# A change to a kernel

A Trainium2 kernel in raw Bass. Each change is traced through the code before it is run; then its result is given, and at the end why.

## The inputs

From the reference program:

~~~python
D_MODEL = 1024
BATCH = 1
SEQ = 128
DEPTH = 2
DEC_BATCH = 1
DEC_SEQ = 512
PAST_LEN = 128
GRID_W = 64
N_MIXERS = 2
N_ATTN_LAYERS = (DEPTH + N_MIXERS - 1) // N_MIXERS
N_POOL_LAYERS = DEPTH // N_MIXERS
N_HEADS = 8
N_KV_HEADS = 2
HEAD_DIM = 128
GROUP = N_HEADS // N_KV_HEADS
QKV_DIM = (N_HEADS + 2 * N_KV_HEADS) * HEAD_DIM
ROPE_AXIS_DIM = HEAD_DIM // 2
ROPE_THETA = 10000.0
Q_BLOCK = 128
POOL_WINDOWS = (2, 4, 8, 16)
N_POOL_GROUPS = 4
POOL_GROUP_DIM = D_MODEL // N_POOL_GROUPS
PEER_HEADS = 8
PEER_N_KEYS = 128
PEER_N_EXPERTS = PEER_N_KEYS * PEER_N_KEYS
PEER_TOPK = 16
PEER_QUERY_DIM = 256
PEER_HALF = PEER_QUERY_DIM // 2
PEER_BLOCK = 128
EPS = 1e-6
kernel_name = "hybrid_dit_gqa_pool_peer_step"
_drawn_inputs = setup_inputs
def setup_inputs(seed: int = 0) -> dict:
    key = jax.random.key(seed)
    ks = jax.random.split(key, 24)
    f32 = jnp.float32
    nrm = lambda k, shp: jax.random.normal(k, shp, f32)
    return {
        "x_prompt": nrm(ks[0], (BATCH, SEQ, D_MODEL)),
        "x_sample": nrm(ks[1], (DEC_BATCH, DEC_SEQ, D_MODEL)),
        "cache_k": nrm(ks[2], (DEC_BATCH, N_ATTN_LAYERS, PAST_LEN, N_KV_HEADS, HEAD_DIM)),
        "cache_v": nrm(ks[3], (DEC_BATCH, N_ATTN_LAYERS, PAST_LEN, N_KV_HEADS, HEAD_DIM)),
        "c": nrm(ks[4], (DEC_BATCH, D_MODEL)),
        "c_ctx": nrm(ks[5], (D_MODEL,)),
        "ada_w": nrm(ks[6], (DEPTH, D_MODEL, 6 * D_MODEL)) * (0.5 * D_MODEL ** -0.5),
        "ada_b": nrm(ks[7], (DEPTH, 6 * D_MODEL)) * 0.02,
        "norm_mix_g": 1.0 + 0.1 * nrm(ks[8], (DEPTH, D_MODEL)),
        "norm_ffn_g": 1.0 + 0.1 * nrm(ks[9], (DEPTH, D_MODEL)),
        "final_norm_g": 1.0 + 0.1 * nrm(ks[10], (D_MODEL,)),
        "attn_w_qkv": nrm(ks[11], (N_ATTN_LAYERS, D_MODEL, QKV_DIM)) * D_MODEL ** -0.5,
        "attn_q_norm_g": 1.0 + 0.1 * nrm(ks[12], (N_ATTN_LAYERS, HEAD_DIM)),
        "attn_k_norm_g": 1.0 + 0.1 * nrm(ks[13], (N_ATTN_LAYERS, HEAD_DIM)),
        "attn_w_o": nrm(ks[14], (N_ATTN_LAYERS, N_HEADS * HEAD_DIM, D_MODEL)) * (N_HEADS * HEAD_DIM) ** -0.5,
        "pool_w": nrm(ks[15], (N_POOL_LAYERS, N_POOL_GROUPS, POOL_GROUP_DIM, POOL_GROUP_DIM)) * POOL_GROUP_DIM ** -0.5,
        "pool_scale": 1.0 + 0.1 * nrm(ks[16], (N_POOL_LAYERS, D_MODEL)),
        "peer_wq": nrm(ks[17], (DEPTH, D_MODEL, PEER_HEADS * PEER_QUERY_DIM)) * D_MODEL ** -0.5,
        "peer_keys": nrm(ks[18], (DEPTH, PEER_HEADS, 2, PEER_N_KEYS, PEER_HALF)) * PEER_HALF ** -0.5,
        "peer_u": nrm(ks[19], (DEPTH, PEER_N_EXPERTS, D_MODEL)) * D_MODEL ** -0.5,
        "peer_v": nrm(ks[20], (DEPTH, PEER_N_EXPERTS, D_MODEL)),
    }
def setup_inputs(seed=0):
    import zlib
    import numpy as np
    out = dict(_drawn_inputs(seed))
    spreads = {}
    factors = {'attn_q_norm_g': 2.679}
    for name, (base, spread) in spreads.items():
        noise = np.random.default_rng([zlib.crc32(name.encode()), seed]).standard_normal(out[name].shape)
        drawn = base * np.exp(spread * noise) if base else spread * noise
        out[name] = __import__('jax').numpy.asarray(drawn.astype(out[name].dtype))
    for name, factor in factors.items():
        out[name] = (out[name] * factor).astype(out[name].dtype)
    return out
~~~

## The kernel

This version passes the check below. Parts that the changes do not touch are left out, as marked.

~~~python
from contextlib import ExitStack
import numpy as np
import concourse.bass as bass
from concourse import mybir
ALU = mybir.AluOpType
ACT = mybir.ActivationFunctionType
AX = mybir.AxisListType
F32 = mybir.dt.float32
U32 = mybir.dt.uint32
P = 128
D = 1024
K = D // P
DEPTH = 2
TS, TP = 512, 128
T = TS + TP
TILES = T // P
SEGS = ((0, TS), (TS, T))
NH, NKV, HD = 8, 2, 128
KT = (P + TS) // P
SCALE = HD ** -0.5
# ... lines 21 to 26 left out
NCAND = CANDS - 1
# ... lines 28 to 32 left out
PW = PAD + TS + 2 * PAD + TP + PAD
PSEG = ((PAD, PAD + TS), (3 * PAD + TS, 3 * PAD + T))
LOWEST = -3.0e38
GT = 2
DT = TILES - GT
TD = DT * P
NG = GT * P
# ... lines 40 to 43 left out
ROWS = NG // ITERS
# ... lines 45 to 52 left out
TH = T // 2
# ... lines 54 to 77 left out
def order_of_units():
    def norm(i):
        return [(("norm", i), "A"), (("ntok", i), "A"), (("nrow", i), "A")]
    def ada(some, i):
        return ([(("ada",) + some[i], "A")] if i < len(some) else []) + ([(("adat",) + some[i - 1], "A")] if i else [])
    first = lambda kind, j: ((kind,) + ADA_FIRST[j], "M")
    o = [first("ada", 0), first("ada", 1), first("adat", 0), (("norm", 0), "A"), first("ada", 2), (("ntok", 0), "A"),
         first("adat", 1), first("ada", 3), (("nrow", 0), "N"), first("adat", 2), first("adat", 3)]
    o += [(("proj", NH), "A"), (("proj", NH + 1), "A"), (("hsum", NH), "A"), (("v", 0), "A"), (("hsum", NH + 1), "A")]
    o += [(("v", t), "A") for t in range(1, TILES)]
    for h in range(NH):
        o.append((("proj", h), "A"))
# ... lines 90 to 93 left out
        o += [(("rot", NH + i), "D") for i in range(NKV)] if h == 0 else [(("rot", h - 1), "D")]
    o += [(("qsum", 1), "M"), (("rot", NH - 1), "D"), (("qtok", 1), "M")]
    n_att = NH * TILES
    for n in range(n_att + 3):
        if n < n_att:
            o.append((("score", n), "A"))
# ... lines 100 to 103 left out
        if n >= 3 and (n - 3) % TILES == TILES - 1:
            o.append((("pv", (n - 3) // TILES), "M"))
        if 2 <= n < n_att + 2:
            o.append((("pt", n - 2), "T"))
# ... lines 108 to 147 left out
def build(nc, ins, outs):
# ... lines 149 to 151 left out
    A, Dn, Tn, Mn, Nn = {}, {}, {}, {}, {}
    BEFORE, R, R_END = {}, {}, {}
    for name, cls in ORDER:
        if cls == "X":
            BEFORE[name[1]] = len(A)
# ... lines 157 to 161 left out
        table = {"A": A, "D": Dn, "T": Tn, "M": Mn, "N": Nn}[cls]
# ... lines 163 to 188 left out
    CN = {c[0]: n for n, c in enumerate(chunks)}
    for unit, first_use in SHARED.items():
        CN[unit] = CN[first_use]
    with ExitStack() as ctx:
        def sb(name, shape, dt=F32, where=None):
            return (where or ctx).enter_context(nc.sbuf_tensor(name, shape, dt))
        def sem(name):
            return ctx.enter_context(nc.semaphore(name))
        bankA = [ctx.enter_context(nc.psum_tensor(f"bankA{i}", [P, 1024], F32)) for i in range(2)]
        bankD = [ctx.enter_context(nc.psum_tensor(f"bankD{i}", [P, 1024], F32)) for i in range(2)]
        gates_d = nc.dram_tensor("gates_scratch", [TD // TB, P, NKEY, TB], F32).ap()
        xT = sb("xT", [P, K, T])
        with ExitStack() as plain:
            hT = sb("hT", [P, K, T], where=plain)
        hlo = sb("hlo", [P, K, T], F32R)
        small = sb("small", [P, N_SMALL])
        const = sb("const", [P, N_CONST])
        epsb = sb("epsb", [P, 1])
        rstd = sb("rstd", [P, TILES])
        cs = sb("cs", [P, K, CW])
        mod = sb("mod", [P, DEPTH, 6, K, 2])
# ... lines 210 to 216 stand in the diff
        ident = const[:, C_ID:C_ID + P]
        ones = const[:, C_ONE:C_ONE + P]
        rotp = const[:, C_ROT:C_ROT + P]
        iota = const[:, C_IO:C_IO + P]
        fold = const[:, C_SEL:C_SEL + 2]
        first_of = const[:, C_TH:C_TH + TOPK]
        with ExitStack() as front:
            std = sb("std", [P, T], where=front)
            keys = sb("keys", [P, HP, NKEY], where=front)
            adar = sb("adar", [P, 2, CH], where=front)
            wch = sb("wch", [P, 2, K * CH], where=front)
            with ExitStack() as att:
                trig = sb("trig", [P, 2, TS], where=att)
                kA = sb("kA", [P, NKV, KT * P], where=att)
                kP = sb("kP", [P, NKV, P], where=att)
                vA = sb("vA", [P, KT, NKV * HD], where=att)
                vP = sb("vP", [P, NKV * HD], where=att)
                PTp = sb("PTp", [P, 2, P], where=att)
                prob = sb("prob", [P, 2, KT * P], where=att)
                with ExitStack() as plain:
                    headw = sb("headw", [P, 10 * T], where=plain)
                headr = sb("headr", [P, 10 * T], F32R, where=att)
                rq = sb("rq", [P, 2, TILES * QG], where=att)
                rqn = sb("rqn", [P, 2, TILES * QG], where=att)
                ropes = sb("ropes", [P, 2, TS], where=att)
                smx = sb("smx", [P, 2, 4], where=att)
                with ExitStack() as wide:
                    qT = sb("qT", [P, HP, T], where=wide)
                    sq = sb("sq", [P, K, T], where=wide)
                qTr = sb("qTr", [P, HP, T], F32R, where=att)
                hhi = sb("hhi", [P, K, T], F32R, where=att)
            QT, OT = qT[:, 0:NH, :], qT[:, NH:2 * NH, :]
            rows_of = lambda i, n: headw[:, i * T:(i + n) * T].rearrange("p (b t) -> p b t", t=T)
            qraw, hsq, hstd, qn = rows_of(0, 2), rows_of(2, QG), rows_of(2 + QG, 2), rows_of(4 + QG, 2)
            ohi, olo = qTr[:, 0:NH, :], qTr[:, NH:2 * NH, :]
            def split_pair(flat, b):
                pair = flat[:, b * 2 * D:(b + 1) * 2 * D]
                return pair[:, 0:D], pair[:, D:2 * D]
# ... lines 255 to 261 stand in the diff
                mask = sb("mask", [P, 2, HALF, TOPK, TOPK], where=rt)
                sc = sb("sc", [P, SCR, 4, NKEY], where=rt)
                sc2 = sb("sc2", [P, 8, NKEY], where=rt)
                cand = sb("cand", [P, HALF, CANDS], where=rt)
                cand2 = sb("cand2", [P, HALF, CANDS], where=rt)
                top = sb("top", [P, 2, HALF, TOPK], where=rt)
                topi = sb("topi", [P, 2, HALF, TOPK], U32, where=rt)
                topf = sb("topf", [P, 2, HALF, TOPK], where=rt)
                csv = sb("csv", [P, HALF, TOPK], where=rt)
                csi = sb("csi", [P, HALF, TOPK], U32, where=rt)
                pick = sb("pick", [P, 3, HALF * TOPK], U32, where=rt)
                low4 = sb("low4", [P, 1], U32, where=rt)
                i12 = sb("i12", [P, 2, 2, PH * TOPK], where=rt)
                gt = sb("gt", [P, 2, PH * TOPK], where=rt)
                pickT = sb("pickT", [P, 3, P], where=rt)
                qtok = sb("qtok", [P, CH], where=rt)
                qTt = sb("qTt", [P, CH], where=rt)
            with ExitStack() as pl:
                pads = sb("pads", [P, K, PW], where=pl)
                win2 = sb("win2", [P, 2, 2, PW], where=pl)
                adap = sb("adap", [P, len(ADA_POOL) - 1, K * CH], where=pl)
            with ExitStack() as dn:
# ... lines 284 to 303 left out
        own = [A[("nrow", 2 * L + 1)] % 2 for L in range(DEPTH)]
# ... lines 305 to 307 left out
        htok_bank = [[bankA[own[L]], bankD[1]] for L in range(DEPTH)]
        iotap = bankD[0][:, 512:512 + P]
        gsum = bankD[0][:, 512 + P:512 + P + PH]
        gpeak = bankD[0][:, 512 + P + PH:512 + P + PH + HALF]
        ytok = uraw[:, :, :].rearrange("p s d -> p (s d)")[:, 0:DT * D].rearrange("p (t d) -> p t d", d=D)
        abank = [bankA[0][:, 512 * i:512 * i + TD] for i in range(2)]
        ybank = [bankA[1], bankD[0], bankD[1]]
# ... lines 315 to 317 left out
        att_in = sem("att_in")
# ... lines 319 to 321 left out
        early_ready = [sem(f"early_ready{i}") for i in range(len(EARLY))]
        adap_ready = [sem(f"adap_ready{i}") for i in range(len(ADA_POOL) - 1)]
        row_ready = [sem(f"row_ready{i}") for i in range(RING)]
        a_full = sem("a_full")
        a_free = sem("a_free")
        d_full = sem("d_full")
        d_free = sem("d_free")
        t_full = sem("t_full")
        t_free = sem("t_free")
        m_full = sem("m_full")
        m_free = sem("m_free")
        r_full = sem("r_full")
        r_free = sem("r_free")
        qT_full = sem("qT_full")
        qT_copied = sem("qT_copied")
        cond_ready = sem("cond_ready")
        cs_zeroed = sem("cs_zeroed")
        whi_ready = sem("whi_ready")
        wlo_first = sem("wlo_first")
        wlo_ready = sem("wlo_ready")
        row_full = sem("row_full")
# ... lines 343 to 348 stand in the diff
        h_ready = sem("h_ready")
        hsq_ready = sem("hsq_ready")
        qn_ready = sem("qn_ready")
        kn_ready = sem("kn_ready")
        rope_done = sem("rope_done")
        negmax_ready = sem("negmax_ready")
        prob_ready = sem("prob_ready")
        pooled_ready = sem("pooled_ready")
        sc_full = sem("sc_full")
        sc_copied = sem("sc_copied")
        mask_ready = sem("mask_ready")
        mask_scaled = sem("mask_scaled")
        mask_folded = sem("mask_folded")
        mask_halved = sem("mask_halved")
        mask_done = sem("mask_done")
        sc_used = sem("sc_used")
        gexp_in = sem("gexp_in")
        gexp_out = sem("gexp_out")
        routed = sem("routed")
        pickT_full = sem("pickT_full")
        pickT_ready = sem("pickT_ready")
# ... lines 370 to 406 left out
        NSPLIT = NH + NKV + 2
        QFIRST = NKV + 2
# ... lines 409 to 414 left out
        def split_source(u):
            w = wch[:, split_chunk(u) % 2, :].rearrange("p (k n) -> p k n", n=CH)
            if NKV <= u < QFIRST:
                k0 = (u - NKV) * (K // 2)
                return w[:, k0:k0 + K // 2, NKV * HD:CH]
            return w[:, :, u % 4 * P:(u % 4 + 1) * P]
        def split_parts(u):
            some = vw_split if NKV <= u < QFIRST else pw_split if u < NSPLIT else ow_split
            n = NKV * HD if NKV <= u < QFIRST else P
            return [part.rearrange("p (k n) -> p k n", n=n) for part in some[u % 2]]
        def turned_head(n):
            return bankD[0][:, n % 2 * 512:n % 2 * 512 + TS]
        def of_unit(table, n):
            h, t = divmod(n, TILES)
# ... lines 429 to 433 left out
        def _(sp):
# ... lines 435 to 486 left out
            for n, (name, last) in enumerate(chunks):
                if n >= 2 and name != ("pool",):
                    u = chunks[n - 2][1]
                    if u in A:
                        sp.wait_ge(a_full, A[u] + 1)
                    elif u in R:
                        sp.wait_ge(r_full, R[u] + 1)
                    elif u in Mn:
                        sp.wait_ge(m_full, Mn[u] + 1)
# ... lines 496 to 505 left out
                if name == ("qkv", 0):
                    sp.dma_start(trig[:, :, :], trig_d).then_inc(att_in, 16)
                    sp.dma_start(kA[:, :, 0:P], ck_d).then_inc(att_in, 16)
                    sp.dma_start(vA[:, 0, :], cv_d).then_inc(att_in, 16)
                    sp.dma_start(keys[:, :, :], keys_d[0]).then_inc(keys_ready, 16)
                if name == ("wo", 1):
                    sp.wait_ge(rope_done, NH + NKV)
                    sp.dma_start(nk_d, kP[:, :, :]).then_inc(out_done, 16)
                    sp.wait_ge(a_free, A[("v", TILES - 1)] + 1)
# ... lines 515 to 531 left out
        def _(pool):
            pool.sem_inc(hotg_ready, 1)
            for u in range(QFIRST):
                pool.wait_ge(whi_ready, u + 1)
                hi, lo = split_parts(u)
                pool.tensor_tensor(lo, split_source(u), hi.bitcast(F32), ALU.subtract).then_inc(wlo_first, 1)
            for L in range(DEPTH):
                if L == 1:
                    pool.wait_ge(d_full, Dn[("ob", 0, K - 1)] + 1)
                    pool.memset(pads[:, :, 0:PAD], 0.0)
                    pool.memset(pads[:, :, PAD + TS:3 * PAD + TS], 0.0)
# ... lines 543 to 581 left out
                def gather_ring(table, i, it, g):
                    pool.wait_ge(rows_free, it * ROWS + (g * RING + 1))
                    rows_of = bass.ds(i * ROWS + g * RING, RING) if not isinstance(i, int) else slice(
# ... lines 585 to 597 left out
                pool.tensor_tensor(hl[:, :, :], hT[:, :, 0:TD], hh[:, :, :].bitcast(F32), ALU.subtract
# ... lines 599 to 610 left out
        def _(act):
# ... lines 612 to 615 left out
            def turn_and_score(u):
                L = u // CHUNKS
                act.wait_ge(qT_full, u + 1)
                act.copy(qTt[:, :], turned[L]).then_inc(qT_copied, 1)
# ... lines 620 to 622 left out
                act.copy(sc[:, u % SCR, :, :], scored[L].rearrange("p (c n) -> p c n", n=NKEY)).then_inc(sc_copied, 1)
# ... lines 624 to 626 left out
            def keep_gates(L, t):
                for half in range(2):
                    n0 = ((L * DT + t) * 2 + half) * (TB // HOT)
                    act.wait_ge(stored[half], 16 * (L * DT + t + 1))
                    with act.Fori(0, TB // HOT // 2) as k:
                        for b in range(2):
                            act.wait_ge(g_full, k * 2 + (n0 + b + 1 + SLOTS))
                            act.copy(gbuf[:, half, :, bass.ds(k * 2 * HOT + b * HOT, HOT)],
                                     bankD[1][:, b * 512:(b + 1) * 512].rearrange("p (t i) -> p i t", i=NKEY)
                                     ).then_inc(g_out, 1)
            def route(L):
                waiting = None
                for name in route_order(L):
                    kind = name[0]
                    if kind == "wq":
# ... lines 642 to 647 left out
                        act.copy(qtok[:, :], ring[L][n % 2]).then_inc(r_free, 1)
# ... lines 649 to 652 left out
                    if kind == "ada":
                        n = R[name]
                        act.wait_ge(r_full, n + 1)
                        act.copy(adar[:, name[2] % 2, :], ring[L][n % 2]).then_inc(r_free, 1)
                    elif kind == "adat":
# ... lines 658 to 660 left out
                        act.copy(mod[:, name[1], j // 2, 4 * (j % 2):4 * (j % 2) + 4, :],
# ... lines 662 to 668 left out
                    elif kind == "htok":
                        act.wait_ge(stored[1], 16 * ((L + 1) * DT + 1))
                        act.copy(hh[:, :, :], hT[:, :, 0:TD]).then_inc(split_h, 1)
                        for j in range(GT):
                            act.wait_ge(htok_full, L * GT + j + 1)
                            act.copy(htok[:, j, :], htok_bank[L][j][:, :]).then_inc(htok_ready, 1)
                exponent(L, TILES - 1)
            def experts(L):
                def split_u(q, b, c, n):
# ... lines 678 to 680 left out
                    act.copy(uh[:, c, :], uraw[:, b, c * D:(c + 1) * D]).then_inc(uh_ready, 1)
                def group(g, last=False):
                    for c in range(GROUP):
# ... lines 684 to 693 left out
                        act.copy(vh[:, c % 2, :], vraw[:, b, c % 2 * D:(c % 2 + 1) * D]).then_inc(vh_ready, 1)
                        act.wait_ge(wm_ready, q + 5)
                        act.copy(wh[:, c % 2, :], wt[:, c % 2, :]).then_inc(wh_ready, 1)
# ... lines 697 to 705 left out
                act.activation(actg[:, :], aval[:, :], ACT.Gelu).then_inc(gelu_done, 1)
# ... lines 707 to 710 left out
                act.copy(ytok[:, 0, :], ybank[0][:, :]).then_inc(yt_act, 1)
                act.copy(ytok[:, 2, :], ybank[2][:, :]).then_inc(yt_act, 1)
            def split_weight(u):
                n = split_chunk(u)
                act.wait_ge(chunk_ready[n % 2], 16 * (n // 2 + 1))
                act.copy(split_parts(u)[0], split_source(u)).then_inc(whi_ready, 1)
            def shift(i):
                L, half = divmod(i, 2)
                for k in range(K):
                    act.wait_ge(scaled, i * K + k + 1)
                    dst = [hhi[:, k, a:b] for a, b in SEGS] if i == 0 else [pads[:, k, q0:q1] if i == 2 else hT[:, k, a:b] for (a, b), (q0, q1) in zip(SEGS, PSEG)]
                    for c, (a, b) in enumerate(SEGS):
                        last = act.activation(dst[c], hT[:, k, a:b], ACT.Identity,
                                              bias=mod[:, L, 3 * half, k, c:c + 1])
                    last.then_inc(h_ready, 1)
                if i:
                    act.sem_inc(a_free, 1)
            act.sem_inc(gelu_ready, 2)
            act.sem_inc(g_out, 2)
            for name, cls in ORDER:
                kind = name[0]
                if kind == "experts":
                    route(name[1])
                    experts(name[1])
# ... lines 735 to 740 stand in the diff
                bank = bankD[1] if cls == "M" else bankA[n % 2]
                if kind == "norm":
                    i = name[1]
                    if i == 0:
                        act.wait_ge(step, 1)
                    act.activation(actg[:, 0:1], epsb[:, 0:1], ACT.Sqrt)
                    for k in range(K):
                        if i == 0:
                            act.wait_ge(x_ready[k // XK], 16)
                        if i in (1, 3):
                            act.wait_ge(d_free, Dn[("wo", k) if i == 1 else ("pool", k | 1)] + 1)
                        elif i:
                            act.wait_ge(d_free, Dn[("ob", i // 2 - 1, k)] + 1)
                        act.activation(sq[:, k, :], xT[:, k, :], ACT.Square).then_inc(sq_ready, 1)
                    act.wait_ge(a_full, n + 1)
                    act.copy(std[:, :], bank[:, 0:T]).then_inc(a_free, 1)
                    continue
                if kind == "nrow":
                    if name[1] < 4:
                        shift(name[1])
                    continue
                if kind == "score":
                    act.wait_ge(negmax_ready, name[1] + 1)
                    if name[1] >= 2:
                        act.wait_ge(t_full, Tn[("pt", name[1] - 2)] + 1)
                act.wait_ge(m_full if cls == "M" else a_full, n + 1)
                free = m_free if cls == "M" else a_free
                if kind == "ada":
                    act.copy(adar[:, name[2] % 2, :], bank[:, 0:CH]).then_inc(free, 1)
                elif kind == "adat":
                    L, j = name[1:]
                    act.copy(mod[:, L, j // 2, 4 * (j % 2):4 * (j % 2) + 4, :],
# ... lines 773 to 779 left out
                elif kind == "qsum":
                    act.copy(std[:, :], bank[:, 0:T]).then_inc(m_free, 1)
                elif kind == "qtok":
                    act.activation(rq[:, name[1], :], bank[:, 0:TILES * QG], ACT.Sqrt, bias=epsb[:, 0:1],
                                   scale=1.0 / HD).then_inc(m_free, 1)
                elif kind == "proj" and name[1] < NH:
                    h = name[1]
                    halves = bank[:, :].rearrange("p (s n) -> p s n", n=512)[:, :, 0:TH]
                    if h >= QG:
                        act.wait_ge(m_full, Mn[("qsum", 0)] + 1)
# ... lines 790 to 792 left out
                    act.activation(QT[:, h, TS:T], bank[:, 512 + TS - TH:512 + T - TH], ACT.Identity, scale=gain)
                    act.wait_ge(rope_done, h + 1)
                    act.activation(qn[:, h % 2, :].rearrange("p (s n) -> p s n", n=TH), halves, ACT.Identity,
                                   scale=gain).then_inc(a_free, 1)
                    act.wait_ge(a_free, n + 1)
                    act.sem_inc(qn_ready, 1)
                    if h < NH - 2:
                        split_weight(QFIRST + h + 2)
                elif kind == "proj":
                    b = name[1] % 2
                    halves = bank[:, :].rearrange("p (s n) -> p s n", n=512)[:, :, 0:TH]
                    act.activation(hsq[:, b, :].rearrange("p (s n) -> p s n", n=TH), halves, ACT.Square
                                   ).then_inc(hsq_ready, 1)
                    act.copy(qraw[:, b, :].rearrange("p (s n) -> p s n", n=TH), halves).then_inc(a_free, 1)
                    split_weight(QFIRST + name[1] - NH)
                elif kind == "hsum":
                    act.activation(hstd[:, name[1] % 2, :], bank[:, 0:T], ACT.Sqrt, bias=epsb[:, 0:1],
                                   scale=1.0 / HD).then_inc(a_free, 1)
                elif kind == "ntok":
                    act.activation(rstd[:, :], bank[:, 0:TILES], ACT.Sqrt, bias=epsb[:, 0:1],
                                   scale=1.0 / (CW * D)).then_inc(a_free, 1)
                elif kind == "v":
                    dst = vA[:, 1 + name[1], :] if name[1] < TILES - 1 else vP[:, :]
                    act.copy(dst, bank[:, 0:NKV * HD]).then_inc(a_free, 1)
# ... lines 817 to 822 stand in the diff
                    act.copy(OT[:, name[1], :], bank[:, 0:T]).then_inc(m_free, 1)
                    act.wait_ge(m_free, n + 1)
                    act.copy(ohi[:, name[1], :], OT[:, name[1], :]).then_inc(ohi_ready, 1)
                    if name[1] == NH - 2:
                        act.wait_ge(rope_done, NH + NKV)
                        split_weight(NSPLIT)
                        split_weight(NSPLIT + 1)
        @block.vector
        def _(v):
            steps = [0]
            def then(ins):
                steps[0] += 1
                ins.then_inc(step, 1)
                v.wait_ge(step, steps[0])
            def mark(ins):
                steps[0] += 1
                ins.then_inc(step, 1)
                return steps[0]
            def modulation(L, j0, j1, norms):
                bias = small[:, O_B + L * 6 * K:O_B + (L + 1) * 6 * K].rearrange("p (j k) -> p j k", j=6)
                last = ("adat", L, j1 * D // CH - 1)
                if last in Mn:
                    v.wait_ge(m_free, Mn[last] + 1)
                elif last in R:
                    v.wait_ge(r_free, R[last] + 1)
                else:
                    v.wait_ge(a_free, A[last] + 1)
# ... lines 850 to 859 left out
            def norm(i):
                L, n = divmod(i, 2)
                v.wait_ge(a_free, A[("ntok", i)] + 1)
# ... lines 863 to 867 left out
                if i:
                    n_row = A[("nrow", i)]
                    row = bankA[n_row % 2]
                    v.wait_ge(a_full, n_row + 1)
                else:
                    row = bankD[0]
                    v.wait_ge(row_full, 1)
                for k in range(K):
                    for c, (a, b) in enumerate(((0, T),) if i == 4 else SEGS):
# ... lines 877 to 880 left out
                if i == 0:
                    for k in range(K):
                        v.wait_ge(h_ready, k + 1)
                        for c, (a, b) in enumerate(SEGS):
                            last = v.scalar_tensor_tensor(out=hlo[:, k, a:b], in0=hT[:, k, a:b],
                                                          scalar=mod[:, 0, 0, k, c:c + 1], in1=hhi[:, k, a:b].bitcast(F32),
                                                          op0=ALU.add, op1=ALU.subtract)
                        last.then_inc(hlo_ready, 1)
            def weight_rest(u):
                v.wait_ge(whi_ready, u + 1)
                hi, lo = split_parts(u)
                v.tensor_tensor(lo, split_source(u), hi.bitcast(F32), ALU.subtract).then_inc(wlo_ready, 1)
            def head_rest(h):
                v.wait_ge(ohi_ready, h + 1)
                v.tensor_tensor(olo[:, h, :], OT[:, h, :], ohi[:, h, :].bitcast(F32), ALU.subtract).then_inc(olo_ready, 1)
            def update(name, m, gate_of, segs=SEGS, halves=False):
                n = Dn[name]
                v.wait_ge(d_full, n + 1)
                for a, b in segs:
                    c = 0 if a < TS else 1
                    o = 512 - TH if halves and a >= TH else 0
                    last = v.scalar_tensor_tensor(out=xT[:, m, a:b], in0=bankD[n % 2][:, a + o:b + o],
# ... lines 903 to 905 left out
            def attention():
                v.wait_ge(att_in, 48)
                def key_norm(j):
                    v.wait_ge(a_free, A[("hsum", NH + j)] + 1)
                    then(v.reciprocal(hstd[:, j, :], hstd[:, j, :]))
                    g = small[:, O_H + 1:O_H + 2]
                    v.scalar_tensor_tensor(out=kP[:, j, :], in0=qraw[:, j, TS:T], scalar=g, in1=hstd[:, j, TS:T],
                                           op0=ALU.mult, op1=ALU.mult)
                    v.scalar_tensor_tensor(out=qn[:, j, 0:TS], in0=qraw[:, j, 0:TS], scalar=g, in1=hstd[:, j, 0:TS],
                                           op0=ALU.mult, op1=ALU.mult).then_inc(kn_ready, 1)
                def rotary(head):
# ... lines 917 to 924 left out
                    v.tensor_tensor(ropes[:, 0, :], qn[:, b, 0:TS], trig[:, 0, :], ALU.mult)
# ... lines 926 to 928 left out
                    dst = QT[:, head, 0:TS] if head < NH else kA[:, head - NH, P:KT * P]
                    v.tensor_tensor(dst, ropes[:, 0, :], ropes[:, 1, :], ALU.add).then_inc(rope_done, 1)
                def query_factors(g):
                    v.wait_ge(m_free, Mn[("qtok", g)] + 1)
# ... lines 933 to 935 left out
                for j in range(NKV):
                    key_norm(j)
                    weight_rest(QFIRST + j)
                for j in range(NKV):
# ... lines 940 to 943 left out
                    rotary(h)
                for g in range(2):
                    query_factors(g)
                def row_max(n):
                    w = KT * P if n % TILES < TILES - 1 else P
                    u = A[("score", n)]
                    if n >= 2:
                        v.wait_ge(prob_ready, n - 1)
                    v.wait_ge(a_full, u + 1)
                    then(v.tensor_reduce(smx[:, n % 2, 0:1], bankA[u % 2][:, 0:w], AX.X, ALU.max))
                    v.tensor_scalar(smx[:, n % 2, 1:2], smx[:, n % 2, 0:1], of_unit(rqn, n), None, ALU.mult
                                    ).then_inc(negmax_ready, 1)
                def normalise(n):
                    w = KT * P if n % TILES < TILES - 1 else P
                    v.wait_ge(a_free, A[("score", n)] + 1)
                    then(v.reciprocal(smx[:, n % 2, 3:4], smx[:, n % 2, 2:3]))
                    v.tensor_scalar(prob[:, n % 2, 0:w], prob[:, n % 2, 0:w], smx[:, n % 2, 3:4], None, ALU.mult
                                    ).then_inc(prob_ready, 1)
                def keep_transposed(n):
                    h, t = divmod(n, TILES)
                    if t == 0 and h >= 2:
# ... lines 965 to 977 stand in the diff
                        keep_transposed(n - 2)
                    if n % TILES == TILES - 1 and n // TILES >= 1:
                        head_rest(n // TILES - 1)
                weight_rest(NSPLIT)
                weight_rest(NSPLIT + 1)
                head_rest(NH - 1)
                modulation(0, 2, 5, (1,))
                for m in range(K):
                    update(("wo", m), m, (0, 2), ((0, TH), (TH, TS), (TS, T)), True)
                    if m < K - 2:
                        weight_rest(NSPLIT + m + 2)
            def pooling():
                v.wait_ge(pads_zeroed, 1)
                edge = C_RT
                for j, win in enumerate(WINDOWS):
                    half = win // 2
                    v.wait_ge(h_ready, 2 * K + 2 * j + 2)
                    if j:
                        v.wait_ge(pooled_ready, j)
                    centre = pads[:, 2 * j:2 * j + 2, :]
                    s, w, d, cur = 1, PW, 0, centre
# ... lines 999 to 1011 left out
                    for c, (a, b) in enumerate(SEGS):
                        q0, q1 = PSEG[c]
                        last = v.scalar_tensor_tensor(out=sq[:, 2 * j:2 * j + 2, a:b], in0=cur[:, :, q0 - half:q1 - half],
                                                      scalar=1.0 / win, in1=centre[:, :, q0:q1],
                                                      op0=ALU.mult, op1=ALU.subtract)
# ... lines 1017 to 1022 left out
            def routing(L):
                by_tile = lambda x: x[:, :].rearrange("p (s t) -> p t s", t=GT)
                heads = lambda x: x.rearrange("p (h k) -> p h k", k=TOPK)
                def search(t, p):
# ... lines 1027 to 1075 left out
                    rest = [mark(v.match_replace(out=cand2[:, h, 0:NCAND], in_to_replace=csv[:, h, 0:8],
                                                 in_values=cand[:, h, 0:NCAND], imm_value=LOWEST)) for h in range(HALF)]
                    for h in range(HALF):
                        v.wait_ge(step, rest[h])
# ... lines 1080 to 1087 left out
                    last = v.tensor_tensor(heads(gt[:, t % 2, hf * n:(hf + 1) * n]), csv[:, :, :],
                                           gpeak.unsqueeze(2).to_broadcast([P, HALF, TOPK]), ALU.subtract)
# ... lines 1090 to 1118 left out
                    v.tensor_tensor(topf[:, 0, :, 1:TOPK], topi[:, 0, :, 1:TOPK], topi[:, 0, :, 0:TOPK - 1], ALU.subtract)
# ... lines 1120 to 1139 left out
                def one_hots(t):
                    v.wait_ge(pickT_full, t + 1 + L * DT)
                    v.wait_ge(hotg_ready, (t + L * DT) * (P // HOT) + 1)
                    v.tensor_copy(pickT[:, :, :], bankD[0][:, 0:3 * P].rearrange("p (j t) -> p j t", j=3)
# ... lines 1144 to 1180 left out
            def experts(L):
                def split_u(q, b, c):
                    v.wait_ge(uh_ready, q + 1)
                    v.tensor_tensor(ul[:, c, :], uraw[:, b, c * D:(c + 1) * D], uh[:, c, :].bitcast(F32), ALU.subtract
# ... lines 1185 to 1197 left out
                def group(g, row, last=False):
                    for c in range(GROUP):
# ... lines 1200 to 1206 left out
                        v.tensor_tensor(vl[:, c % 2, :], vraw[:, b, c % 2 * D:(c % 2 + 1) * D],
                                        vh[:, c % 2, :].bitcast(F32), ALU.subtract).then_inc(vl_ready, 1)
                        v.wait_ge(wh_ready, q + 1)
                        v.tensor_tensor(wl[:, c % 2, :], wt[:, c % 2, :], wh[:, c % 2, :].bitcast(F32), ALU.subtract
# ... lines 1211 to 1222 left out
                with v.Fori(0, ITERS) as g:
                    group(g, u_row)
                    v.wait_ge(rows_free, g * ROWS + (L * 2 * ITERS * ROWS + ROWS + RING))
                    v.tensor_copy(aval[:, bass.ds(g * ROWS, ROWS)], a8[:, :]).then_inc(step, 1)
# ... lines 1227 to 1252 left out
                v.wait_ge(rows_free, RING + (L + 1) * 2 * NG)
# ... lines 1254 to 1278 left out
        def _(pe):
            def chunk(name, cols=CH):
                if name[1:] in ADA_POOL[:-1]:
                    i = ADA_POOL.index(name[1:])
                    pe.wait_ge(adap_ready[i], 16)
                    return adap[:, i, :].rearrange("p (k n) -> p k n", n=cols)
                if name in EARLY:
                    i = EARLY.index(name)
                    pe.wait_ge(early_ready[i], 16)
                    return early_buf[i].rearrange("p (k n) -> p k n", n=cols)
                n = CN[name]
                pe.wait_ge(chunk_ready[n % 2], 16 * (n // 2 + 1))
                return wch[:, n % 2, :].rearrange("p (k n) -> p k n", n=cols)
# ... lines 1292 to 1294 left out
            def keep_warm(n):
                for i in range(n):
                    pe.matmul(bankD[1][:, 512:1024], ident, const[:, 0:512], start=True, stop=True)
# ... lines 1298 to 1316 left out
            def gates(L, t):
                with pe.Fori(0, P // HOT // SLOTS) as k:
                    for b in range(SLOTS):
# ... lines 1320 to 1323 left out
                        for j in range(HOT):
                            last = pe.matmul(bankD[1][:, o + j * P:o + (j + 1) * P],
                                             hot[:, b, 1, j, :], hot[:, b, 0, j, :], start=True, stop=True)
                        last.then_inc(g_full, 1)
            def picks(L, t):
# ... lines 1329 to 1334 left out
                pe.transpose(bankD[0][:, 0:P], i12[:, t % 2, 0, :], ident)
                pe.transpose(bankD[0][:, P:2 * P], i12[:, t % 2, 1, :], ident)
                pe.transpose(bankD[0][:, 2 * P:3 * P], gt[:, t % 2, :], ident).then_inc(pickT_full, 1)
# ... lines 1338 to 1390 left out
            def experts(L):
# ... lines 1392 to 1421 left out
                pe.wait_ge(a_free, BEFORE[L])
# ... lines 1423 to 1428 left out
            def first_high_parts(bank0, bank1):
# ... lines 1430 to 1432 left out
                for k in range(K):
                    pe.wait_ge(h_ready, k + 1)
                    for bank, w, first in ((bank0, hi0, k == 0), (bank1, hi1, k == 0), (bank0, lo0, False)):
                        if w is lo0 and k == 0:
                            pe.wait_ge(wlo_first, 1)
                        for i in range(2):
                            pe.matmul(bank[:, i * 512:i * 512 + TH], w[:, k, :], hhi[:, k, i * TH:(i + 1) * TH],
                                      start=first, stop=False)
                pe.wait_ge(wlo_first, 2)
                for k in range(K):
                    for i in range(2):
                        pe.matmul(bank1[:, i * 512:i * 512 + TH], lo1[:, k, :], hhi[:, k, i * TH:(i + 1) * TH],
                                  start=False, stop=False)
            def high_part(c, bank):
# ... lines 1447 to 1450 left out
                for k in range(K):
                    for w, first in ((hi, k == 0), (lo, False)):
                        for i in range(2):
                            pe.matmul(bank[:, i * 512:i * 512 + TH], w[:, k, :], hhi[:, k, i * TH:(i + 1) * TH],
                                      start=first, stop=False)
            def low_part(c, bank):
                hi = split_parts(split_of(c))[0]
                for k in range(K):
                    if c == NH:
                        pe.wait_ge(hlo_ready, k + 1)
                    for i in range(2):
                        last = pe.matmul(bank[:, i * 512:i * 512 + TH], hi[:, k, :], hlo[:, k, i * TH:(i + 1) * TH],
# ... lines 1463 to 1467 left out
            for name, cls in ORDER:
# ... lines 1469 to 1473 left out
                n = {"A": A, "D": Dn, "T": Tn, "M": Mn, "N": Nn}[cls][name]
                bank = {"A": bankA[n % 2], "D": bankD[n % 2], "T": bankD[0], "M": bankD[1], "N": bankD[0]}[cls]
                full = {"A": a_full, "D": d_full, "T": t_full, "M": m_full, "N": row_full}[cls]
                if kind in ("ntok", "nrow") and name[1] in (1, 3):
                    keep_warm(1)
                if cls == "T" and n:
                    pe.wait_ge(t_free, n)
                if cls == "M" and n:
                    pe.wait_ge(m_free, n)
                if cls in ("A", "D") and n >= 2:
                    pe.wait_ge(a_free if cls == "A" else d_free, n - 1)
# ... lines 1485 to 1493 left out
                elif kind == "adat":
                    if cls == "M":
                        pe.wait_ge(m_free, Mn[("ada",) + name[1:]] + 1)
                    else:
                        pe.wait_ge(a_free, A[("ada",) + name[1:]] + 1)
# ... lines 1499 to 1502 left out
                elif kind == "norm":
                    pe.wait_ge(const_ready, 16)
                    for k in range(K):
                        pe.wait_ge(sq_ready, name[1] * K + k + 1)
                        g0 = k % CG * CW
                        for a, b in SEGS:
                            last = pe.matmul(bank[g0:g0 + CW, a:b], ones[:, 0:CW], sq[:, k, a:b], start=k < CG,
                                             stop=k >= K - CG, tile_position=(0, g0))
                elif kind == "ntok":
                    pe.wait_ge(a_free, A[("norm", name[1])] + 1)
# ... lines 1513 to 1519 left out
                elif kind == "proj":
                    c = name[1]
                    if c == NH:
                        pe.wait_ge(a_free, n)
# ... lines 1524 to 1531 left out
                elif kind == "qsum":
                    pe.wait_ge(hsq_ready, NKV + (name[1] + 1) * QG)
# ... lines 1534 to 1538 left out
                elif kind == "qtok":
                    pe.wait_ge(m_free, Mn[("qsum", name[1])] + 1)
# ... lines 1541 to 1543 left out
                elif kind == "rot":
# ... lines 1545 to 1549 left out
                    last = pe.matmul(turned_head(n), rotp, qn[:, head % 2, 0:TS], start=True, stop=True)
                elif kind == "v":
                    t = name[1]
                    y = bank[:, 0:NKV * HD]
                    for k in range(K):
                        u = NKV + k // (K // 2)
# ... lines 1556 to 1559 left out
                        tok = slice(t * P, (t + 1) * P)
                        pe.matmul(y, hhi[:, k, tok], hi, start=k == 0, stop=False)
                        pe.matmul(y, hhi[:, k, tok], lo, start=False, stop=False)
                        last = pe.matmul(y, hlo[:, k, tok], hi, start=False, stop=k == K - 1)
                elif kind == "score":
                    h, t = divmod(name[1], TILES)
                    if t == 0:
                        pe.wait_ge(rope_done, NKV + h + 1)
                    if name[1] == 0:
                        pe.wait_ge(att_in, 48)
                    kv = h // (NH // NKV)
                    q = QT[:, h, t * P:(t + 1) * P]
                    if t < TILES - 1:
                        pe.matmul(bank[:, 0:512], q, kA[:, kv, 0:512], start=True, stop=True)
                        last = pe.matmul(bank[:, 512:KT * P], q, kA[:, kv, 512:KT * P], start=True, stop=True)
                    else:
                        last = pe.matmul(bank[:, 0:P], q, kP[:, kv, :], start=True, stop=True)
                elif kind == "pt":
                    if name[1] == 0:
                        pe.wait_ge(d_free, Dn[("rot", NH - 1)] + 1)
                    pe.wait_ge(prob_ready, name[1] + 1)
                    for j in range(KT if name[1] % TILES < TILES - 1 else 1):
                        last = pe.transpose(bank[:, j * P:(j + 1) * P], prob[:, name[1] % 2, j * P:(j + 1) * P], ident)
                elif kind == "pv":
                    h = name[1]
# ... lines 1585 to 1593 stand in the diff
                    u = NSPLIT + m
                    pe.wait_ge(whi_ready, u + 1)
                    pe.wait_ge(wlo_ready, u - QFIRST + 1)
                    hi, lo = split_parts(u)
                    for h in range(NH):
                        if m == 0:
                            pe.wait_ge(ohi_ready, h + 1)
                        for w, first in ((hi, h == 0), (lo, False)):
                            for i in range(2):
                                pe.matmul(bank[:, i * 512:i * 512 + TH], w[:, h, :], ohi[:, h, i * TH:(i + 1) * TH],
                                          start=first, stop=False)
                        if m == 0:
                            pe.wait_ge(olo_ready, h + 1)
                        for i in range(2):
                            last = pe.matmul(bank[:, i * 512:i * 512 + TH], hi[:, h, :], olo[:, h, i * TH:(i + 1) * TH],
                                             start=False, stop=h == NH - 1)
                elif kind == "ob":
                    L, m = name[1:]
                    if m == 0:
                        pe.wait_ge(yt_act, (L + 1) * 2)
                        pe.wait_ge(yt_dve, L + 1)
                        pe.wait_ge(rows_free, RING + (L + 1) * 2 * NG)
# ... lines 1616 to 1618 left out
                elif kind == "pool":
# ... lines 1620 to 1622 left out
                    for k in range(2):
                        for a, b in SEGS:
                            last = pe.matmul(bank[:, a:b], w[:, 2 * (m // 2) + k, (m % 2) * P:(m % 2 + 1) * P],
                                             sq[:, 2 * (m // 2) + k, a:b], start=k == 0, stop=k == 1)
# ... lines 1627 to 1629 left out
def shape_constants():
# ... lines 1631 to 1633 left out
    quarter = HD // 4
    for d in range(HD):
        axis, r = divmod(d, 2 * quarter)
# ... lines 1637 to 1646 left out
    t = np.arange(TS)
# ... lines 1648 to 1658 left out
def kernel(x_prompt, x_sample, cache_k, cache_v, c, c_ctx, ada_w, ada_b, norm_mix_g, norm_ffn_g,
# ... lines 1660 to 1664 left out
    cols = lambda a: np.ascontiguousarray(a.reshape(-1, P).T)
# ... lines 1666 to 1668 left out
    xT = np.ascontiguousarray(x.T.reshape(K, P, T).transpose(1, 0, 2))
    cond = np.stack([cols(arr["c"][0]), cols(arr["c_ctx"])], 2).reshape(P, 2 * K)
    gains = [arr["norm_mix_g"][0], arr["norm_ffn_g"][0], arr["norm_mix_g"][1], arr["norm_ffn_g"][1], arr["final_norm_g"]]
    small = np.concatenate(
        [cond, cols(arr["ada_b"])] + [cols(g) for g in gains]
        + [arr["attn_q_norm_g"].T, arr["attn_k_norm_g"].T, cols(arr["pool_scale"])], 1)
    const, trig = shape_constants()
    ck = np.ascontiguousarray(arr["cache_k"][0, 0].transpose(2, 1, 0))
    cv = np.ascontiguousarray(arr["cache_v"][0, 0]).reshape(P, NKV * HD)
# ... lines 1678 to 1689 left out
    outs = dict(yT=(P, K, T), nk=(P, NKV, P), nv=(P, NKV * HD))
# ... lines 1691 to 1695 left out
    y = np.ascontiguousarray(np.asarray(r["out_yT"]).transpose(2, 1, 0)).reshape(T, D)
    new_k = np.asarray(r["out_nk"]).transpose(2, 1, 0).reshape(1, 1, TP, NKV, HD)
    new_v = np.asarray(r["out_nv"]).reshape(1, 1, TP, NKV, HD)
    return y[None, TS:], y[None, :TS], np.ascontiguousarray(new_k), new_v
~~~

## The check

Each version is built for the chip and then run in the instruction-level simulator with its race detector on. The run must end, and the outputs must be finite and agree with the reference within bounds. A version can fail by a data race, a semaphore race, a deadlock, NaN or inf, wrong values, a read of memory that it has not written, or a refusal by the build. The simulator fills memory that was never written with NaN and refuses most reads of bytes that still belong to an earlier tile.

## Change 1, to the kernel above

~~~diff
--- before.py
+++ after.py
@@ -210,7 +210,9 @@
         amod = sb("amod", [P, DEPTH, 2, K, 2])
         idx = sb("idx", [P, NG], U32)
         gate = sb("gate", [P, NG])
-        aval = sb("aval", [P, NG])
+        with ExitStack() as plain:
+            aval = sb("aval", [P, NG], where=plain)
+        vlast = sb("vlast", [P, NKV * HD], F32R)
         actg = sb("actg", [P, NG])
         a8 = sb("a8", [P, ROWS])
         idxc = sb("idxc", [P, 2, RING], U32)
@@ -255,7 +257,10 @@
             pw_split = [split_pair(olo.rearrange("p h t -> p (h t)"), b) for b in range(2)]
             vw_split = [split_pair(ohi.rearrange("p h t -> p (h t)")[:, D:NH * T], b) for b in range(2)]
             ow_split = [split_pair(headr, b) for b in range(2)]
-            PT = sq[:, :, :].rearrange("p k t -> p (k t)").rearrange("p (b j q) -> p b j q", b=2, j=KT)
+            parts_of = lambda x: x[:, :, :].rearrange("p k t -> p (k t)").rearrange("p (b j q) -> p b j q", b=2, j=KT)
+            PTh, PTl = parts_of(hhi), parts_of(hlo)
+            v0 = headr[:, 10 * T - (2 * KT - 1) * NKV * HD:10 * T].rearrange("p (j n) -> p j n", n=NKV * HD)
+            vhi, vlo = v0[:, 0:KT, :], v0[:, KT:2 * KT - 1, :]
             with ExitStack() as rt:
                 gbuf = sb("gbuf", [P, 2, NKEY, TB], where=rt)
                 hot = sb("hot", [P, SLOTS, 2, HOT, P], where=rt)
@@ -343,6 +348,9 @@
         hlo_ready = sem("hlo_ready")
         ohi_ready = sem("ohi_ready")
         olo_ready = sem("olo_ready")
+        vhi_ready = sem("vhi_ready")
+        vlo_ready = sem("vlo_ready")
+        pth_ready = sem("pth_ready")
         sq_ready = sem("sq_ready")
         scaled = sem("scaled")
         rstd_ready = sem("rstd_ready")
@@ -735,6 +743,13 @@
                 if kind == "wo" and name[1] < K - 2:
                     act.wait_ge(d_full, Dn[name] + 1)
                     split_weight(NSPLIT + name[1] + 2)
+                if cls == "T" and name[1] % TILES < TILES - 1:
+                    h, t = divmod(name[1], TILES)
+                    if t == 0 and h >= 2:
+                        act.wait_ge(m_full, Mn[("pv", h - 2)] + 1)
+                    act.wait_ge(t_full, Tn[name] + 1)
+                    act.copy(PTh[:, h % 2, :, t * P:(t + 1) * P],
+                             bankD[0][:, 0:KT * P].rearrange("p (j q) -> p j q", q=P)).then_inc(pth_ready, 1)
                 if cls not in ("A", "M"):
                     continue
                 n = (Mn if cls == "M" else A)[name]
@@ -817,6 +832,10 @@
                 elif kind == "score":
                     b = name[1] % 2
                     w = KT * P if name[1] % TILES < TILES - 1 else P
+                    if name[1] == 0:
+                        act.wait_ge(att_in, 48)
+                        act.wait_ge(a_free, A[("v", TILES - 1)] + 1)
+                        act.copy(vhi, vA[:, :, :]).then_inc(vhi_ready, 1)
                     act.activation(prob[:, b, 0:w], bank[:, 0:w], ACT.Exp, bias=smx[:, b, 1:2],
                                    scale=of_unit(rq, name[1]), accum_out=smx[:, b, 2:3]).then_inc(a_free, 1)
                 elif kind == "pv":
@@ -965,13 +984,20 @@
                         v.wait_ge(m_full, Mn[("pv", h - 2)] + 1)
                     v.wait_ge(t_full, Tn[("pt", n)] + 1)
                     if t < TILES - 1:
-                        v.tensor_copy(PT[:, h % 2, :, t * P:(t + 1) * P],
-                                      bankD[0][:, 0:KT * P].rearrange("p (j q) -> p j q", q=P)).then_inc(t_free, 1)
+                        v.wait_ge(pth_ready, h * (TILES - 1) + t + 1)
+                        v.tensor_tensor(PTl[:, h % 2, :, t * P:(t + 1) * P],
+                                        bankD[0][:, 0:KT * P].rearrange("p (j q) -> p j q", q=P),
+                                        PTh[:, h % 2, :, t * P:(t + 1) * P].bitcast(F32), ALU.subtract).then_inc(t_free, 1)
                     else:
                         v.tensor_copy(PTp[:, h % 2, :], bankD[0][:, 0:P]).then_inc(t_free, 1)
                 for n in range(NH * TILES + 2):
                     if n < NH * TILES:
                         row_max(n)
+                    if n == 2:
+                        v.wait_ge(vhi_ready, 1)
+                        v.tensor_tensor(vlo, vA[:, 0:KT - 1, :], vhi[:, 0:KT - 1, :].bitcast(F32), ALU.subtract)
+                        v.tensor_tensor(vlast[:, :], vA[:, KT - 1, :], vhi[:, KT - 1, :].bitcast(F32), ALU.subtract
+                                        ).then_inc(vlo_ready, 1)
                     if 1 <= n <= NH * TILES:
                         normalise(n - 1)
                     if n >= 2:
@@ -1585,9 +1611,13 @@
                     kv = h // (NH // NKV)
                     pe.wait_ge(t_free, Tn[("pt", h * TILES + TILES - 1)] + 1)
                     pe.wait_ge(a_free, A[("v", TILES - 1)] + 1)
+                    pe.wait_ge(vlo_ready, 1)
                     for j in range(KT):
-                        pe.matmul(bank[:, 0:TS], vA[:, j, kv * HD:(kv + 1) * HD], PT[:, h % 2, j, :],
-                                  start=j == 0, stop=j == KT - 1)
+                        cols = slice(kv * HD, (kv + 1) * HD)
+                        pe.matmul(bank[:, 0:TS], vhi[:, j, cols], PTh[:, h % 2, j, :], start=j == 0, stop=False)
+                        pe.matmul(bank[:, 0:TS], vhi[:, j, cols], PTl[:, h % 2, j, :], start=False, stop=False)
+                        rest = vlo[:, j, cols] if j < KT - 1 else vlast[:, cols]
+                        pe.matmul(bank[:, 0:TS], rest, PTh[:, h % 2, j, :], start=False, stop=j == KT - 1)
                     last = pe.matmul(bank[:, TS:T], vP[:, kv * HD:(kv + 1) * HD], PTp[:, h % 2, :], start=True, stop=True)
                 elif kind == "wo":
                     m = name[1]
~~~

### Trace

1. Hunks, in order.
- `aval` moves under `with ExitStack() as plain`, and `vlast` [P, 256] F32R is allocated after it closes.
- `PT` (a view of `sq`) becomes `PTh` over `hhi` and `PTl` over `hlo`. `v0`, `vhi` and `vlo` are views of the end of `headr`.
- Semaphores `vhi_ready`, `vlo_ready` and `pth_ready` are new.
- ScalarE gains a branch for class "T" units that copies bankD[0] to `PTh`.
- ScalarE's score 0 gains a copy of `vA` to `vhi`.
- VectorE's `keep_transposed` subtracts into `PTl`, and its loop writes `vlo` and `vlast` at n == 2.
- TensorE's `pv` waits on `vlo_ready` and issues three products per j.

2. Does `vlast` fit where `aval` was? `aval` has NG = 2*128 = 256 words and `vlast` has NKV*HD = 256 words, 1024 bytes each, so the following tensors keep their addresses. `vlast` is written in attention and last read by pv 7. The printed accesses to `aval` are `v.tensor_copy(aval[...])` in `experts(L)` and the Gelu, both after attention. No printed line uses `aval` earlier; some norm and modulation lines are left out.

3. Shapes of the views. `hhi` and `hlo` hold 8*640 = 5120 words per partition. b=2, j=5 leaves q = 512, so `PTh[:, h % 2, :, t*P:(t+1)*P]` is [P, 5, 128] with t up to 3, ending at 512. The PSUM view of bankD[0] 0:640 is [P, 5, 128] as well. `v0` starts at 6400 - 9*256 = 4096. `vhi` takes 4096..5376 and `vlo` (four rows) takes 5376..6400. The fifth low row is `vlast`. Rows match: `vlo` gets `vA[:, 0:4]`, `vlast` gets `vA[:, 4]`.

4. Who else owns `headr` 4096..6400? `ow_split` is `split_pair(headr, b)`, spanning 0..2048 and 2048..4096, so `split_weight(NSPLIT)` at pv 6 ends exactly where `v0` begins. With ten rows, QG = 4: `qraw` 0..1280, `hsq` 1280..3840, `hstd` 3840..5120, `qn` 5120..6400. Thus `vhi` overwrites `hstd` and part of `qn`, and `vlo` overwrites the rest of `qn`.

5. Are those readers finished when ScalarE writes `vhi`? The score branch first executes `act.wait_ge(negmax_ready, 1)`. VectorE gives that from `row_max(0)`, after `key_norm`, the rotary calls and `query_factors` in its program. The last rotary reads `qn` and needs TensorE's rot result, so TensorE has read `qn` too. `then(v.tensor_reduce(...))` also puts a completion wait before the increment. `hstd` is read only by `key_norm` in the printed lines. The `hsq` that qsum reads ends at 3840. For `vlo`, VectorE writes later still. This overlap is ordered.

6. Is `vA` complete before `vhi`? Row 0 comes by DMA, covered by `act.wait_ge(att_in, 48)`: three transfers of 16, the full count. Rows 1..4 are ScalarE's copies for v 0..3, and `A[("v", TILES - 1)] + 1` on `a_free` covers them and v 4. These increments come before score 0 in `ORDER`, so the wait can be met.

7. Do old contents of `hhi` and `hlo` still have readers? TensorE reads both in proj and v units, all ahead of the scores in `ORDER`. The skill's TensorE page says MATMULs start and complete in program order, so `t_full` for pt 0 implies these reads are over. ScalarE waits `t_full` before `PTh`; VectorE waits `t_full` before `PTl`. Later, norm 1 overwrites `sq` (the bytes of `hhi`) after `d_free` of wo k, and TensorE's wo follows pv 7. `hT` is rewritten after that norm's sums.

8. Buffer reuse over heads. For h=0,1 the halves are fresh. For h=2, t=0 (pt 10), ScalarE waits `m_full` for pv 0 before overwriting `PTh` half 0, and VectorE has the same wait before `PTl`. The last such case, h=7, waits on pv 5. Later t values follow on the same queues.

9. `pth_ready` counts. ScalarE increments for t<4 only. For pt 0 the wait is 1; pt 3 gives 4; pt 5 (h=1, t=0) waits 1*4+0+1 = 5; pt 18 (h=3, t=3) waits 16; pt 38 (h=7, t=3) waits 32. The total is 8*4 = 32. Only ScalarE increments, one step each. These match.

10. PSUM bank sharing in bankD[0]. ScalarE reads it after `t_full`; VectorE reads it only after `pth_ready`; TensorE overwrites after `t_free` n. For t=4 ScalarE does not touch it. So the three engines' uses form a chain, and no two reads collide, which the skill's PSUM page would count as a collision.

11. Could the chain lock? Take trip n=2. TensorE issues score 2, then pt 0. ScalarE runs score 2 after `negmax_ready` 3 and `t_full` of pt 0, then copies `PTh`. VectorE runs row_max(2), waits `vhi_ready` (given at score 0, before score 0's activation), writes `vlo`/`vlast`, does normalise(1), then keep_transposed(0), waiting for `pth_ready` 1. ScalarE's score 2 needs only row_max(2), already issued, and pt 0, which needs `prob_ready` 1 from trip 1. No return edge appears.

12. A middle trip, n=8: pv 0 precedes pt 6. Pv 0 needs `t_free` of pt 4, `t_free` count 5, given in trip 6, and TensorE pt 6 needs count 6, given in trip 7. ScalarE's pv 0 waits only on TensorE. VectorE's `head_rest(0)` occurs in trip 9, and needs ScalarE's pv 0 from position 8. At the end, ScalarE handles pt 39 as t=4 without waiting, and pv 7 follows `t_free` 40. pv 6 in position 38 waits on weight chunks whose earlier users are ahead of it in `ORDER`. Some units at `ORDER` lines 100-103 are unseen, but TensorE and ScalarE share that order.

13. `pv` reads. `PTh` is ordered through `pth_ready` into VectorE, then `t_free`. `PTl` comes directly by `t_free`. `vhi` comes through `vhi_ready` to `vlo_ready`. The `vlo` instruction has no increment of its own; the increment is on the following VectorE instruction. Is that sufficient? The skill states ScalarE/VectorE queues are strict FIFO, and the two are consecutive writes on that engine, with the second's completion signalled. The kernel's `update` also signals only `last`, which agrees but is not the ground. The write set is covered.

14. Arithmetic. hi*hi + hi*lo + lo*hi leaves out only lo*lo, which is small. Flags: start only at j=0 first product, stop only at j=4 third product; all in bankD[1] 0:512, one bank. The `TS:T` product sits in the next bank with its own start. Both operands of every new product are F32R; `vP`/`PTp` remain F32 together. The hi parts are produced by F32R-output copies, and the subtractions read them with `bitcast(F32)`.

15. Operand legality. `PTl`'s tensor_tensor has one PSUM input and one SBUF input, within the one-PSUM-input rule. The `vlo` subtraction has two SBUF inputs both starting at partition 0, so the quadrant hang rule does not apply. Outputs are in SBUF with 4-byte elements.

16. Other tenants of the `att` area: `rt`, `pl` and `dn` reuse it, with some loads left out. The only addresses whose lifetime grows are `hlo`, `aval`'s bytes and the `headr` tail. No printed writer touches them during the scores.

17. Weighing. The riskiest new access is the `vhi` write over `hstd` and `qn`; it is closed by `act.wait_ge(negmax_ready, name[1] + 1)`, behind all rotaries. Second is the two-reader use of bankD[0], closed by `v.wait_ge(pth_ready, h * (TILES - 1) + t + 1)`. The remaining doubt lies in left-out lines that might touch the `headr` tail or `aval` early. The forecast is a pass.

Verdict before the run: it passes the check (chance of passing: 86 in 100).

### Result

The version passed the check.

## Why change 1 passed

A near version failed with a data race:

~~~text
RaceCondition: Single-core race (core 0)
WRITE(hhi) without proper synchronization with prior op READ(sqr) which is DVE instruction #96, but this WRITE is only synchronized with DVE instructions through #95.
Prior Instruction I-4601 : DVE TensorTensor wait:S[vhi_ready]>=1 out=[dt.float32r@sqr_set+1280:[[5120, 128], [1, 1280]]] in=[dt.float32@vA_set:[[1280, 128], [1, 1280]], dt.float32@sqr_set:[[5120, 128], [1, 1280]]] op=AluOpType.subtract  update:S[vlo_ready]++1
Current Instruction I-2323 : ACT TensorCopy wait:S[t_full]>=1 out=[dt.float32r@hhi_set:[[5120, 128], [512, 5], [1, 128]]] in=[dt.float32@bankD0_set:[[1024, 128], [1, 640]]]  update:S[pth_ready]++1
~~~

From that version to this one:

~~~diff
--- before.py
+++ after.py
@@ -211,5 +211,7 @@
         idx = sb("idx", [P, NG], U32)
         gate = sb("gate", [P, NG])
-        aval = sb("aval", [P, NG])
+        with ExitStack() as plain:
+            aval = sb("aval", [P, NG], where=plain)
+        vlast = sb("vlast", [P, NKV * HD], F32R)
         actg = sb("actg", [P, NG])
         a8 = sb("a8", [P, ROWS])
@@ -243,7 +245,5 @@
                 with ExitStack() as wide:
                     qT = sb("qT", [P, HP, T], where=wide)
-                    with ExitStack() as plain:
-                        sq = sb("sq", [P, K, T], where=plain)
-                    sqr = sb("sqr", [P, K, T], F32R, where=wide)
+                    sq = sb("sq", [P, K, T], where=wide)
                 qTr = sb("qTr", [P, HP, T], F32R, where=att)
                 hhi = sb("hhi", [P, K, T], F32R, where=att)
@@ -260,7 +260,6 @@
             parts_of = lambda x: x[:, :, :].rearrange("p k t -> p (k t)").rearrange("p (b j q) -> p b j q", b=2, j=KT)
             PTh, PTl = parts_of(hhi), parts_of(hlo)
-            vflat = sqr[:, :, :].rearrange("p k t -> p (k t)")
-            vhi, vlo = [vflat[:, i * KT * NKV * HD:(i + 1) * KT * NKV * HD].rearrange("p (j n) -> p j n", j=KT)
-                        for i in range(2)]
+            v0 = headr[:, 10 * T - (2 * KT - 1) * NKV * HD:10 * T].rearrange("p (j n) -> p j n", n=NKV * HD)
+            vhi, vlo = v0[:, 0:KT, :], v0[:, KT:2 * KT - 1, :]
             with ExitStack() as rt:
                 gbuf = sb("gbuf", [P, 2, NKEY, TB], where=rt)
@@ -997,5 +996,7 @@
                     if n == 2:
                         v.wait_ge(vhi_ready, 1)
-                        v.tensor_tensor(vlo, vA[:, :, :], vhi.bitcast(F32), ALU.subtract).then_inc(vlo_ready, 1)
+                        v.tensor_tensor(vlo, vA[:, 0:KT - 1, :], vhi[:, 0:KT - 1, :].bitcast(F32), ALU.subtract)
+                        v.tensor_tensor(vlast[:, :], vA[:, KT - 1, :], vhi[:, KT - 1, :].bitcast(F32), ALU.subtract
+                                        ).then_inc(vlo_ready, 1)
                     if 1 <= n <= NH * TILES:
                         normalise(n - 1)
@@ -1616,5 +1617,6 @@
                         pe.matmul(bank[:, 0:TS], vhi[:, j, cols], PTh[:, h % 2, j, :], start=j == 0, stop=False)
                         pe.matmul(bank[:, 0:TS], vhi[:, j, cols], PTl[:, h % 2, j, :], start=False, stop=False)
-                        pe.matmul(bank[:, 0:TS], vlo[:, j, cols], PTh[:, h % 2, j, :], start=False, stop=j == KT - 1)
+                        rest = vlo[:, j, cols] if j < KT - 1 else vlast[:, cols]
+                        pe.matmul(bank[:, 0:TS], rest, PTh[:, h % 2, j, :], start=False, stop=j == KT - 1)
                     last = pe.matmul(bank[:, TS:T], vP[:, kv * HD:(kv + 1) * HD], PTp[:, h % 2, :], start=True, stop=True)
                 elif kind == "wo":
~~~

The new high and low parts of V must stay live until pv 7, so their storage is the weak point. Here `v0` takes `headr` words 4096 to 6400. `ow_split` ends at 4096. The older users are `hstd` (3840 to 5120) and `qn` (5120 to 6400), and `act.wait_ge(negmax_ready, name[1] + 1)` holds the `vhi` write until VectorE has passed every `key_norm` and `rotary`. Nine rows of 256 words fill the tail exactly, and the tenth goes to `vlast`, in the bytes of `aval`.

The near version put `vhi` and `vlo` in `sqr`. That lies inside `wide`, whose bytes are reused by `qTr` and `hhi`, and `PTh` is a view of `hhi`. Its message names the pair: the VectorE subtraction I-4601 reads `vhi` and writes `vlo` at `sqr_set+1280`, while the ScalarE copy I-2323 writes `PTh` after only `t_full>=1`. That count comes from pt 0, which waits for `prob_ready` 1, given in trip 1; the subtraction comes in trip 2 after `row_max(2)`, whose `negmax_ready` 3 is the latest VectorE signal that ScalarE has waited for, so nothing orders them. Ordering alone would not have helped: the copy covers words 0 to 128, 512 to 640 and 1024 to 1152 of `vhi`, the kv 0 columns of rows 0, 2 and 4, needed by pv 0 to 3 (wrong values likely, not run). The deciding rule, that overlapping accesses on two engines, at least one of them a write, need a wait, comes from the message; the overlap comes from the code.

On a chip. No chip run of this version is shown, and a pass in the simulator leaves that open.

The trace in hindsight. Steps 4 to 7 decided it: they place V clear of `hhi` and order the reused bytes. Step 4, "`split_weight(NSPLIT)` at pv 6 ends exactly where `v0` begins": NSPLIT is 12, so its pair ends at 2048; that of `NSPLIT + 1` ends at 4096. Step 12, "n=8: pv 0 precedes pt 6": (7 - 3) % 5 = 4, so pv 0 is at n = 7, before pt 5; hence "from position 8" is 7, and "pv 6 in position 38" is 37. No conclusion changes. Steps 2, 5, 12 and 16 leaned partly on left-out lines; the pass settles those doubts for the simulator only, as it does the single increment in step 13.

To carry over. When a change keeps operands in a buffer that shares addresses through closed allocation scopes, compare word ranges and lifetimes with every other view of those bytes, including views added by the same change.
